# A change to a kernel

A Trainium2 kernel in raw Bass. Each change is traced through the code before it is run; then its result is given, and at the end why.

## The inputs

From the reference program:

~~~python
D_MODEL = 1024
BATCH = 1
SEQ = 256
DEPTH = 1
A_HEADS = 8
A_HEAD_DIM = 64
A_WIDTH = A_HEADS * A_HEAD_DIM
DILATED_PATTERNS = ((128, 1), (512, 4), (2048, 16))
BAND_BLOCK = 128
B_HEADS = 4
QK_NOPE_DIM = 128
QK_ROPE_DIM = 64
QK_HEAD_DIM = QK_NOPE_DIM + QK_ROPE_DIM
V_HEAD_DIM = 128
Q_LORA_RANK = 256
KV_LORA_RANK = 256
B_WIDTH = B_HEADS * V_HEAD_DIM
ROPE_THETA = 10000.0
Q_BLOCK = 128
MIX_WIDTH = A_WIDTH + B_WIDTH
IN_PROJ_WIDTH = 3 * A_WIDTH + Q_LORA_RANK + KV_LORA_RANK + QK_ROPE_DIM
NUM_BUCKETS = 32
MAX_DISTANCE = 2048
N_EXPERTS = 32
TOP_K = 4
D_FF = D_MODEL
SWIGLU_LIMIT = 7.0
SWIGLU_ALPHA = 1.702
EXPERT_BLOCK = 256
RMS_EPS = 1e-6
kernel_name = 'hybrid_dilated_mla_moe_block'
_drawn_inputs = setup_inputs
def setup_inputs(seed: int = 0) -> dict:
    key = jax.random.key(seed)
    ks = jax.random.split(key, 20)
    f32 = jnp.float32
    def nrm(k, shape, scale):
        return jax.random.normal(k, shape, f32) * scale
    def gain(k, shape):
        return 1.0 + 0.02 * jax.random.normal(k, shape, f32)
    L = DEPTH
    return {
        'x': nrm(ks[0], (BATCH, SEQ, D_MODEL), 1.0),
        'attn_norm_g': gain(ks[1], (L, D_MODEL)),
        'w_in': nrm(ks[2], (L, D_MODEL, IN_PROJ_WIDTH), D_MODEL ** -0.5),
        'a_q_norm_g': gain(ks[3], (L, A_HEAD_DIM)),
        'a_k_norm_g': gain(ks[4], (L, A_HEAD_DIM)),
        'rel_bias': nrm(ks[5], (NUM_BUCKETS, A_HEADS), 0.5),
        'q_a_norm_g': gain(ks[6], (L, Q_LORA_RANK)),
        'w_q_b': nrm(ks[7], (L, Q_LORA_RANK, B_HEADS * QK_HEAD_DIM), Q_LORA_RANK ** -0.5),
        'kv_a_norm_g': gain(ks[8], (L, KV_LORA_RANK)),
        'w_kv_b': nrm(ks[9], (L, KV_LORA_RANK, B_HEADS * (QK_NOPE_DIM + V_HEAD_DIM)), KV_LORA_RANK ** -0.5),
        'b_q_norm_g': gain(ks[10], (L, QK_HEAD_DIM)),
        'b_k_norm_g': gain(ks[11], (L, QK_HEAD_DIM)),
        'w_out': nrm(ks[12], (L, MIX_WIDTH, D_MODEL), MIX_WIDTH ** -0.5),
        'ffn_norm_g': gain(ks[13], (L, D_MODEL)),
        'router_w': nrm(ks[14], (L, D_MODEL, N_EXPERTS), D_MODEL ** -0.5),
        'router_b': nrm(ks[15], (L, N_EXPERTS), 0.01),
        'w_gate_up': nrm(ks[16], (L, N_EXPERTS, D_MODEL, 2 * D_FF), D_MODEL ** -0.5),
        'b_gate_up': nrm(ks[17], (L, N_EXPERTS, 2 * D_FF), 0.02),
        'w_down': nrm(ks[18], (L, N_EXPERTS, D_FF, D_MODEL), D_FF ** -0.5),
        'b_down': nrm(ks[19], (L, N_EXPERTS, D_MODEL), 0.02),
    }
def setup_inputs(seed=0):
    import zlib
    import numpy as np
    out = dict(_drawn_inputs(seed))
    spreads = {}
    factors = {'attn_norm_g': 3.108,
     'a_q_norm_g': 2.935,
     'a_k_norm_g': 6.662,
     'q_a_norm_g': 4.427,
     'b_q_norm_g': 3.984,
     'b_k_norm_g': 4.424,
     'b_gate_up': 5.194,
     'b_down': 21.341,
     'kv_a_norm_g': 3.209,
     'ffn_norm_g': 2.863,
     'router_b': 10.185}
    for name, (base, spread) in spreads.items():
        noise = np.random.default_rng([zlib.crc32(name.encode()), seed]).standard_normal(out[name].shape)
        drawn = base * np.exp(spread * noise) if base else spread * noise
        out[name] = jnp.asarray(drawn.astype(out[name].dtype))
    for name, factor in factors.items():
        out[name] = (out[name] * factor).astype(out[name].dtype)
    return out
~~~

## The kernel

This version passes the check below. Parts that the changes do not touch are left out, as marked.

~~~python
from contextlib import ExitStack
import numpy as np
import concourse.bass as bass
from concourse import mybir
F32 = mybir.dt.float32
BF16 = mybir.dt.bfloat16
I32 = mybir.dt.int32
ALU = mybir.AluOpType
ACT = mybir.ActivationFunctionType
AX = mybir.AxisListType.X
P = 128
SEQ, D = 256, 1024
TT = SEQ // P
KD = D // P
HALF = 512
# ... lines 16 to 22 left out
EXPERTS, TOP_K, FF = 32, 4, 1024
LIMIT, ALPHA = 7.0, 1.702
EPS = 1e-6
BUCKETS, MAX_DIST = 32, 2048
NEG = -1e30
LOW = -3e38
SLOT = 64
# ... lines 30 to 33 left out
NCHUNK, DCHUNK = 4, 2
def constants():
    eye = np.eye(P, dtype=np.float32)
    iota = np.tile(np.arange(1, 65, dtype=np.float32), (P, 1))
    before = np.triu(np.ones((P, P), np.float32), 1)
# ... lines 39 to 42 left out
    ang = np.arange(SEQ, dtype=np.float32)[:, None] * inv[None, :]
# ... lines 44 to 46 left out
    row = np.arange(P, dtype=np.float32)[:, None]
# ... lines 48 to 56 left out
    onehot = (bucket[None, :] == np.arange(BUCKETS)[:, None]).astype(np.float32)
    lnc = np.where(count > 0, np.log(np.maximum(count, 1)), NEG).astype(np.float32)
    c_rel = np.concatenate([onehot, np.tile(lnc, (BUCKETS, 1))], 1)
# ... lines 60 to 66 left out
    def at(self, name):
        return self.names.index(name) + 1
    def done(self, name, instruction):
        assert self.names[self.next] == name, (self.names[self.next], name)
        self.next += 1
        instruction.then_inc(self.sem, 1)
def layer_kernel(nc, x, attn_norm_g, w_in, a_q_norm_g, a_k_norm_g, rel_bias, q_a_norm_g, w_q_b, kv_a_norm_g,
                 w_kv_b, b_q_norm_g, b_k_norm_g, w_out, ffn_norm_g, router_w, router_b, w_gate_up, b_gate_up,
                 w_down, b_down, c_all, c_rel, out):
    with ExitStack() as ctx:
# ... lines 77 to 80 left out
        ring = sb("ring", [P, 2 * KD * 2 * FF])
        dring = sb("dring", [P, 2 * KD * D])
        GU = [ring[:, b * KD * 2 * FF:(b + 1) * KD * 2 * FF].rearrange("p (k n) -> p k n", k=KD) for b in range(2)]
        DN = [dring[:, b * KD * D:(b + 1) * KD * D].rearrange("p (k n) -> p k n", k=KD) for b in range(2)]
        late = dring[:, KD * D:]
        xs = late[:, 4096:6144].rearrange("p (t n) -> p t n", t=TT)
        hn = sb("hn", [P, TT, D])
        work = sb("work", [P, 4352])
        ident = sb("ident", [P, P])[:, :]
        iota = sb("iota", [P, 64])[:, :]
        eye3 = sb("eye3", [P, EXPERTS])[:, :]
        b_gu = sb("b_gu", [P, HALF])[:, :]
# ... lines 93 to 97 left out
        onehot = sb("onehot", [P, 2, SLOT])
# ... lines 99 to 116 left out
        zeros = y_flat[:, 0:HALF]
# ... lines 118 to 128 left out
        before, ones = gu_flat[:, 640:768], gu_flat[:, 768:896]
        row_id, expert_id = gu_flat[:, 896:897], gu_flat[:, 897:897 + EXPERTS]
        GROUPS = 4
        GROUP = KD * 2 * FF // GROUPS
# ... lines 133 to 141 left out
        T = ring[:, KD * 2 * FF:]
# ... lines 143 to 148 left out
        qTa = tcut(4 * SEQ).rearrange("p (h t) -> p h t", h=4)
        kTa = tcut(4 * SEQ).rearrange("p (h t) -> p h t", h=4)
        qTn = tcut(4 * SEQ).rearrange("p (h t) -> p h t", h=4)
        kTn = tcut(4 * SEQ).rearrange("p (h t) -> p h t", h=4)
        qTr = tcut(4 * SEQ)[:, 0:2 * SEQ].rearrange("p (h t) -> p h t", h=2)
        kTr = tcut(4 * SEQ)[:, 0:2 * SEQ].rearrange("p (h t) -> p h t", h=2)
        bias_a = tcut(A_HEADS * SEQ).rearrange("p (h t) -> p h t", h=A_HEADS)
# ... lines 156 to 159 left out
        assert t0 <= KD * 2 * FF
        rel_at = KD * CE_W - GROUP
        rel_tab = T[0:BUCKETS, rel_at:rel_at + 768]
        rel_rev = T[0:A_HEADS, rel_at + 768:rel_at + 1152]
        rel_sb = T[0:BUCKETS, rel_at + 1152:rel_at + 1160]
        xT = late[:, 6144:8192].rearrange("p (k t) -> p k t", k=KD)
        wqb = late[:, 0:1536].rearrange("p (k n) -> p k n", k=2)
        wkvb = late[:, 1536:3584].rearrange("p (k n) -> p k n", k=2)
        cT = xe_flat.rearrange("p (k t) -> p k t", k=4)
        prob = [work[:, 768:2304].rearrange("p (h k) -> p h k", h=12), late[:, 0:3072].rearrange("p (h k) -> p h k", h=12)]
        mixT = [late[:, 6144 + t * D:6144 + (t + 1) * D].rearrange("p (k t) -> p k t", k=KD) for t in range(TT)]
        h2T = [flat.rearrange("p (k t) -> p k t", k=KD) for flat in (xe_flat, y_flat)]
        sq = hn[:, :, :].rearrange("p t n -> p (t n)")
        probT0 = hn[:, :, :].rearrange("p t n -> p (t n)")
# ... lines 174 to 216 left out
        PAIR = 2 * SLOT
        FINE = 3
        y_out = ring[:, 0:2 * D].rearrange("p (t n) -> p t n", t=TT)
        bank = [ctx.enter_context(nc.psum_tensor(f"bank{i}", [P, HALF], F32)) for i in range(8)]
# ... lines 221 to 237 left out
        place_of = {(t, h): (n, j) for n, (t, hs) in heads_of.items() for j, h in enumerate(hs)}
        jobs += [(n, "dve", f"s{t}h{hs[-1]}") for n, (t, hs) in heads_of.items()]
        jobs += [("pV1", "act", "pV1")]
        jobs += [(f"P0{g}", "act", f"P0{g}") for g in range(3)]
        jobs += [("vA0", "act", "vA0"), ("vB0", "dve", "vB0")]
        jobs += [(f"P1{g}", "dve" if g % 2 else "act", f"P1{g}") for g in range(6)]
        jobs += [("vA1", "act", "vA1"), ("vB1", "dve", "vB1")]
        tail = {"oP00": 0, "oP10": 2, "hT00": 4, "oP01": 1, "hT10": 5, "oP11": 3, "hT01": 4, "lg0": 5, "rank0": 4, "lg1": 5, "hT11": 4, "rank1": 5}
        bank_at = [n % 8 for n in range(len(jobs))] + [(len(jobs) + n) % 8 for n in tail.values()]
        ps_gate, ps_up, ps_a, ps_b = (bank[(len(jobs) + n) % 8] for n in range(4, 8))
        jobs += [(n, "dve", n if n[:4] != "rank" else f"posr{n[4]}") for n in tail]
        tail_done = ("oP00", "oP10", "hT00", "oP01", "hT10", "hT01", "oP11a", "lg0", "oP11b", "rank0", "oP11", "hT11", "lg1", "rank1")
        job_at = {n: i for i, (n, _, _) in enumerate(jobs)}
        def bank_of(name):
            return bank[bank_at[job_at[name]]]
        gate_of, up_of, down_of = (ps_gate, ps_a), (ps_up, ps_b), (ps_up, ps_a)
        y_acc = [[bank_of(f"oP{t}{h}") for h in range(2)] for t in range(TT)]
        pe_steps, dve_steps, act_steps, pool_steps = sem("pe_steps"), sem("dve_steps"), sem("act_steps"), sem("pool_steps")
        def first_home(k):
            ps, k0 = (ps_gate, 0) if k < 2 else (ps_a, 2) if k < 6 else (ps_b, 6)
            return ps, (k - k0) * PAIR
        PE = Steps(pe_steps, list(first_done) + [n for n, _, _ in jobs[:-len(tail)] if n not in first_done] + list(tail_done) + ["cnt", "cum", "gateT", "table"])
        ACTS = Steps(act_steps,
                     ["sqx0", "sqx1"]
                     + [f"{n}{t}" for t in range(2) for n in ("pC", "pE", "pK", "sqc", "sqc_b", "sqe")]
                     + [f"{n}0" for n in ("qba", "qbb", "kva", "kvb", "sqq", "sqk", "pQ", "sqa")]
                     + [f"{n}1" for n in ("qba", "qbb", "kva", "kvb", "sqq", "sqk", "pQ", "sqa")]
                     + ["pV0"]
                     + [f"{n}{t}" for t in range(2) for n in ("tnk", "trq", "trk", "tak")]
                     + [f"e0{h}" for h in range(12)] + [f"e1{h}" for h in range(8)] + ["P00", "P01", "P02"]
                     + [f"e1{h}" for h in range(8, 12)] + ["pV1", "vA0", "P10", "P12", "P14", "vA1"]
                     + ["sq2_00", "sq2_10", "sq2_01", "hn0", "exp0", "sq2_11", "hn1", "exp1"])
        DVE = Steps(dve_steps,
                    ["busy", "gA", "xT00", "xT01", "rx0", "rel", "xT10", "xT11", "rx1", "rc0", "gB", "ga", "gb", "cT0", "rc1", "cT1"]
                    + [f"{n}{t}" for t in range(2) for n in ("sumq", "rq", "sumk", "addk", "rk", "sumA", "rAq", "rAk", "nscale", "kpe", "kscale")]
                    + [f"{n}{t}" for t in range(2) for n in ("tnq", "taq")]
                    + [f"s0h{h}" for h in range(0, 4)] + ["max00"] + [f"s0h{h}" for h in range(4, 8)] + ["max01"]
                    + [f"s0h{h}" for h in range(8, 12)] + ["max02"]
# ... lines 276 to 281 left out
                    + ["posr0", "sel00", "oP11", "hT11", "r21", "x_zero2", "lg1"]
# ... lines 283 to 293 left out
        ld = {n: sem("ld_" + n) for n in ("x0", "x0b", "x1", "g_attn", "gains", "ident", "const", "wCK0", "wCK1", "wCK2", "wCK3", "wCK4", "wCK6", "wQ", "wV", "lora", "rel", "small", "wout0", "wout1",
                                          "bias_a", "b_gu", "b_dn", "gain_pk")}
# ... lines 296 to 298 left out
        dn_loaded = [sem(f"dn_loaded{b}") for b in range(2)]
        gu_last = [[sem(f"gu_last{b}{c}") for c in range(NCHUNK)] for b in range(2)]
        gu_used, dn_used = sem("gu_used"), sem("dn_used")
        select_steps, sel_ready, onehot_ready = sem("select_steps"), sem("sel_ready"), sem("onehot_ready")
# ... lines 303 to 312 left out
        dn_last_loaded = [sem(f"dn_last_loaded{n}") for n in range(len(LAST_DOWN))]
        SEL_OPS = 4
        def fill(t, c, n=1):
            return t[:, c * (KD // NCHUNK):(c + n) * (KD // NCHUNK), :]
# ... lines 317 to 329 stand in the diff
        block = ctx.enter_context(nc.Block())
        @block.sync
        def _(sp):
            w_rows = w_in[0].rearrange("(k p) n -> p k n", p=P)
            w_out_rows = w_out[0].rearrange("(k p) n -> p k n", p=P)
            sp.dma_start(xs[:, 0, 0:HALF], x[0, 0:P, 0:HALF]).then_inc(ld["x0"], 16)
            sp.dma_start(xs[:, 0, HALF:D], x[0, 0:P, HALF:D]).then_inc(ld["x0b"], 16)
            for k, n in SLABS:
                sp.dma_start(w_ce[:, k:k + n], w_rows[:, k:k + n, C_COL:IN_W]).then_inc(ld[f"wCK{k}"], 16)
                sp.dma_start(w_k[:, k:k + n], w_rows[:, k:k + n, 512:1024]).then_inc(ld[f"wCK{k}"], 16)
                if k == 4:
                    sp.dma_start(xs[:, 1, :], x[0, P:SEQ, :]).then_inc(ld["x1"], 16)
            sp.dma_start(iota, c_all[:, P:P + 64]).then_inc(ld["const"], 16)
            sp.dma_start(eye3, c_all[:, P + 64:C_SMALL]).then_inc(ld["const"], 16)
            sp.dma_start(gu_flat[:, 0:C_ALL_W - C_SMALL], c_all[:, C_SMALL:]).then_inc(ld["const"], 16)
            sp.dma_start(wqb, w_q_b[0].rearrange("(k p) n -> p k n", p=P)).then_inc(ld["lora"], 16)
            sp.dma_start(wkvb, w_kv_b[0].rearrange("(k p) n -> p k n", p=P)).then_inc(ld["lora"], 16)
            sp.dma_start(w_q, w_rows[:, :, 0:512]).then_inc(ld["wQ"], 16)
            sp.dma_start(w_v, w_rows[:, :, 1024:1536]).then_inc(ld["wV"], 16)
            for j in range(4):
                sp.dma_start(b_gu[j * EXPERTS:(j + 1) * EXPERTS, :], b_gate_up[0][:, j * HALF:(j + 1) * HALF]).then_inc(ld["b_gu"], 16)
            sp.dma_start(w_out_sb[0], w_out_rows[:, :, 0:HALF]).then_inc(ld["wout0"], 16)
            sp.dma_start(w_out_sb[1], w_out_rows[:, :, HALF:D]).then_inc(ld["wout1"], 16)
            for g, done in ((3, "pE1"), (0, "pK1"), (1, "pQ1")):
                sp.wait_ge(pe_steps, PE.at(done))
                for c in chunks_of(g):
                    sp.dma_start(fill(GU[0], c), gu_dram(0, c)).then_inc(gu_loaded[0][c], 16)
            for g in range(GROUPS):
                if g == 0:
                    sp.wait_ge(dve_steps, DVE.at("max12"))
                if g == 2:
                    sp.wait_ge(pe_steps, PE.at("pV1"))
                    for c in chunks_of(2):
                        sp.dma_start(fill(GU[0], c), gu_dram(0, c)).then_inc(gu_loaded[0][c], 16)
                    sp.wait_ge(pe_steps, PE.at("vB1"))
                for c in chunks_of(g):
                    sp.dma_start(fill(GU[1], c), gu_dram(1, c)).then_inc(gu_loaded[1][c], 16)
            def first_down(b, c, k0, n):
                sp.dma_start(dn_fill(b, c)[:, k0:k0 + n, :], dn_dram(b, c)[:, k0:k0 + n, :]).then_inc(dn_loaded[b], 16)
            first_down(1, 0, 0, 4)
            sp.wait_ge(pe_steps, PE.at("oP10"))
            first_down(0, 0, 0, 4)
            sp.wait_ge(pe_steps, PE.at("oP01"))
            first_down(1, 1, 2, 1)
            sp.wait_ge(pe_steps, PE.at("oP11a"))
            first_down(0, 1, 0, 2)
            sp.wait_ge(act_steps, ACTS.at("hn0"))
# ... lines 377 to 383 left out
            sp.wait_ge(act_steps, ACTS.at("hn1"))
            sp.wait_ge(dve_steps, DVE.at("y_seed11"))
            first_down(1, 1, 1, 1)
            def expert(slot):
                if isinstance(slot, int):
                    return slot
                return sp.value_load(slot_e[0:1, bass.ds(slot, 1)], min_val=0, max_val=EXPERTS - 1)
            def fetch_first():
                e = [expert(b + 2) for b in range(2)]
                for c in range(NCHUNK):
                    sp.wait_ge(gu_first, c + 1)
                    sp.dma_start(fill(GU[0], c)[:, 0:1, :], gu_dram(e[0], c)[:, 0:1, :]).then_inc(gu_half, 16)
                    sp.wait_ge(gu_used, c + 1)
                    sp.dma_start(fill(GU[0], c)[:, 1:2, :], gu_dram(e[0], c)[:, 1:2, :]).then_inc(gu_loaded[0][c - c % 2], 16)
                for c in range(NCHUNK):
                    sp.wait_ge(gu_used, NCHUNK + c + 1)
                    sp.dma_start(fill(GU[1], c), gu_dram(e[1], c)).then_inc(gu_loaded[1][c - c % 2], 16)
                for n in range(2 * DCHUNK):
                    b, c = n // DCHUNK, n % DCHUNK
                    sp.wait_ge(dn_used, n + 1)
                    sp.dma_start(dn_fill(b, c), dn_dram(e[b], c)).then_inc(dn_loaded[b], 16)
            def fetch(i, fine):
                e = [expert(i * 2 + (b + 2)) for b in range(2)]
                m = 1 if fine else 2
                for b in range(2):
                    for c in range(0, NCHUNK, m):
                        sp.wait_ge(gu_used, i * (2 * NCHUNK) + (b * NCHUNK + c + m))
                        sp.dma_start(fill(GU[b], c, m), gu_dram(e[b], c, m)).then_inc(gu_loaded[b][c - c % 2], 16)
                for b in range(2):
                    if fine:
                        for c in range(DCHUNK):
                            sp.wait_ge(dn_used, i * (2 * DCHUNK) + (b * DCHUNK + c + 1))
# ... lines 416 to 422 stand in the diff
                    for c in range(NCHUNK):
                        sp.wait_ge(gu_used, i * (2 * NCHUNK) + (b * NCHUNK + c + 1))
                        sp.dma_start(fill(GU[b], c), gu_dram(e[b], c)).then_inc(gu_last[b][c], 16)
                for n, (b, r, rows) in enumerate(LAST_DOWN):
                    c, k = r // 4, r % 4
                    if k == 0:
                        sp.wait_ge(dn_used, i * (2 * DCHUNK) + b * DCHUNK + c + 1)
                    sp.dma_start(dn_fill(b, c)[:, k:k + rows, :], dn_dram(e[b], c)[:, k:k + rows, :]).then_inc(dn_last_loaded[n], 16)
# ... lines 431 to 439 left out
            for h in range(2):
                for t in range(TT):
                    sp.wait_ge(out_dve if h == 0 else out_ready, t + 1)
                    half = slice(h * HALF, (h + 1) * HALF)
# ... lines 444 to 446 left out
        def _(pe):
            def begin(name):
                n = job_at[name]
                last_here = [m for m in range(n) if bank_at[m] == bank_at[n]][-1:]
                for m in last_here:
# ... lines 452 to 454 left out
                    else:
                        pe.wait_ge(act_steps, ACTS.at(step))
# ... lines 457 to 460 left out
            keep_busy(HALF)
            keep_busy(3 * P)
            pe.wait_ge(ld["ident"], 16)
            pe.wait_ge(ld["g_attn"], 16)
            b = begin("gA")
            PE.done("gA", nc.tensor.transpose(b[:, 0:8], gr_a, ident[0:8, 0:8]))
            def turn_in(t):
                pe.wait_ge(ld[f"x{t}"], 16)
                for g in range(2):
# ... lines 470 to 472 left out
                    for j in range(4):
                        last = nc.tensor.transpose(b[:, j * P:(j + 1) * P], xs[:, t, (4 * g + j) * P:(4 * g + j + 1) * P], ident)
# ... lines 475 to 496 left out
            def turn_latent(t):
                b = begin(f"cT{t}")
                pe.wait_ge(act_steps, ACTS.at(f"pE{t}"))
                for j in range(4):
                    last = nc.tensor.transpose(b[:, j * P:(j + 1) * P], pr[:, t, C_COL + j * P:C_COL + (j + 1) * P], ident)
# ... lines 502 to 514 left out
            for k0, n in SLABS:
                slab(1, k0, n, banks)
                if k0 == 3:
                    pe.wait_ge(ld["gains"], 16 * GAIN_DMAS)
                    b = begin("gB")
                    PE.done("gB", nc.tensor.transpose(b[:, 0:16], gr, ident[0:16, 0:16]))
# ... lines 521 to 531 left out
            def turn(name, blocks):
                b = begin(name)
                for j, src in enumerate(blocks):
                    last = nc.tensor.transpose(b[:, j * P:(j + 1) * P], src, ident)
                PE.done(name, last)
            for t in range(TT):
                pe.wait_ge(act_steps, ACTS.at(f"qbb{t}"))
# ... lines 539 to 547 left out
            def scores(t, even, odd):
                nk = (t + 1) * P
                banks = {even: begin(even), odd: begin(odd)}
                pe.wait_ge(act_steps, ACTS.at(f"tak{t}"))
                pe.wait_ge(dve_steps, DVE.at(f"taq{t}"))
                last = {}
                for pair in zip(*(heads_of[n][1] for n in (even, odd))):
                    outs = [banks[place_of[t, h][0]][:, place_of[t, h][1] * nk:(place_of[t, h][1] + 1) * nk] for h in pair]
                    if pair[0] < A_HEADS:
                        for n, h, o in zip((even, odd), pair, outs):
                            r = slice(64 * (h % 2), 64 * (h % 2) + 64)
                            last[n] = nc.tensor.matmul(o, qTa[r, h // 2, t * P:(t + 1) * P], kTa[r, h // 2, 0:nk], start=True, stop=True)
                    else:
                        for h, o in zip(pair, outs):
                            nc.tensor.matmul(o, qTn[:, h - A_HEADS, t * P:(t + 1) * P], kTn[:, h - A_HEADS, 0:nk], start=True, stop=False)
                        for n, h, o in zip((even, odd), pair, outs):
                            g = h - A_HEADS
                            r = slice(64 * (g % 2), 64 * (g % 2) + 64)
# ... lines 566 to 574 left out
            project("pV1", 1, w_v, 512)
# ... lines 576 to 578 left out
            b = begin("vA0")
            for h in range(8):
                pe.wait_ge(act_steps, ACTS.at(f"P0{h // 4}"))
                last = nc.tensor.matmul(b[64 * (h % 2):64 * (h % 2) + 64, (h // 2) * P:(h // 2 + 1) * P], value(h, 0),
                                        probT0[:, h * P:(h + 1) * P], start=True, stop=True)
            PE.done("vA0", last)
            b = begin("vB0")
            pe.wait_ge(act_steps, ACTS.at("P02"))
# ... lines 587 to 598 left out
            pe.wait_ge(act_steps, ACTS.at("pV1"))
            b = begin("vA1")
            for j in range(4):
                if j % 2:
                    pe.wait_ge(dve_steps, DVE.at(f"P1{j}"))
                else:
                    pe.wait_ge(act_steps, ACTS.at(f"P1{j}"))
# ... lines 606 to 609 left out
            PE.done("vA1", last)
            b = begin("vB1")
            pe.wait_ge(act_steps, ACTS.at("P14"))
# ... lines 613 to 617 left out
            def out_project(t, g):
                pe.wait_ge(ld[f"wout{g}"], 16)
                pe.wait_ge(act_steps, ACTS.at(f"vA{t}"))
# ... lines 621 to 656 left out
            def gather(blocks):
                for k in blocks:
                    o = (ps_a if k < KD // 2 else ps_b)[:, (k % 4) * PAIR:(k % 4 + 1) * PAIR]
                    for t in range(TT):
                        last = nc.tensor.matmul(o, hn[:, t, k * P:(k + 1) * P], sel[:, t, :], start=t == 0, stop=t == TT - 1)
                return last
            def gather_first(blocks, t):
                for k in blocks:
                    ps, at = first_home(k)
                    last = nc.tensor.matmul(ps[:, at:at + PAIR], hn[:, t, k * P:(k + 1) * P], sel[:, t, :], start=False, stop=t == TT - 1,
                                            skip_group_check=True)
                return last
            pe.wait_ge(dve_steps, DVE.at("sel00"))
            pe.wait_ge(act_steps, ACTS.at("hn0"))
# ... lines 671 to 682 stand in the diff
            gather_first(range(2, 4), 1)
            def scatter():
                for t in range(TT):
# ... lines 686 to 703 stand in the diff
                gate_up_rows(b, range(c * KD // NCHUNK, (c + 1) * KD // NCHUNK)).then_inc(gu_used, 1)
            def gate_up(i, b, pieces, fine=False):
                for c in pieces:
# ... lines 707 to 724 left out
            def turn_hidden(n):
                pe.wait_ge(h_ready, n + 1)
                for c in range(4):
                    last = nc.tensor.transpose(ps_gate[:, c * P:(c + 1) * P], g_sb[:, c * P:(c + 1) * P], ident)
                last.then_inc(t_done, 1)
            def place_rows(i):
                pe.wait_ge(sel_ready, i * 2 + 1)
                pe.wait_ge(up_ready, i * 2 + 2)
                for t in range(TT):
                    last = nc.tensor.transpose(ps_b[:, t * P:(t + 1) * P], selG[:, t, :], ident)
                last.then_inc(gt_done, 1)
            def down(b):
                for c in range(DCHUNK):
                    for k in range(4):
                        o = k * P + c * SLOT
                        for h in range(2):
                            last = nc.tensor.matmul(down_of[b][64 * h:64 * h + 64, :], hT[:, o:o + SLOT], DN[b][:, c * 4 + k, h * HALF:(h + 1) * HALF],
                                                    start=c == 0 and k == 0, stop=c == DCHUNK - 1 and k == 3)
                    last.then_inc(dn_used, 1)
            def down_both(i, dn_count):
                pe.wait_ge(hT_ready, i * 2 + 1)
                pe.wait_ge(dn_loaded[0], dn_count)
# ... lines 747 to 755 left out
                pe.wait_ge(dn_loaded[1], dn_count + 16)
                down(1)
            def first_pair():
# ... lines 759 to 761 left out
                gather_first(range(4, 6), 1).then_inc(xet_done, 1)
                gather_first(range(6, KD), 1).then_inc(xet_done, 1)
# ... lines 764 to 774 left out
                for t in range(TT):
                    last = nc.tensor.transpose(gate_ps[:, t * P:(t + 1) * P], gate[:, t, :], ident)
# ... lines 777 to 791 left out
            def pair_of_experts(i, fine):
# ... lines 793 to 800 left out
                turn_hidden(i * 2)
                gate_up(i, 1, range(2, 4), fine)
                scatter()
                place_rows(i)
                down_both(i, i * 32 + 64 if fine else (i + 7) * 16)
            cnt_ps, cum_ps, table_ps = ps_b[0:EXPERTS, 0:1], ps_b[0:EXPERTS, 8:9], ps_b[:, 64:64 + 3 * MORE]
            gate_ps = ps_a[0:EXPERTS, 0:SEQ]
            pe.wait_ge(ld["b_gu"], 64)
            def last_pair(i):
                gate_up_last(i, 0, range(0, 2))
                pe.wait_ge(onehot_ready, i * 2 + 1)
                add_bias(0)
                gate_up_last(i, 0, range(2, 4))
                pe.wait_ge(y_ready, i * 2 + 1)
                scatter()
# ... lines 816 to 828 left out
            def down_last(b, rows, ps, h_sb):
                for r in rows:
                    c, k = r // 4, r % 4
                    for n, (piece_b, piece_r, _) in enumerate(LAST_DOWN):
# ... lines 833 to 835 left out
                    for h in range(2):
                        last = nc.tensor.matmul(ps[64 * h:64 * h + 64, :], h_sb[:, o:o + SLOT], DN[b][:, r, h * HALF:(h + 1) * HALF],
                                                start=r == 0, stop=r == KD - 1)
                if rows[-1] == KD - 1:
# ... lines 840 to 849 left out
            for h, copied in ((0, y_last0), (1, y_last1)):
                for q in range(2):
                    pe.wait_ge(copied, 2 + q)
                    cols = slice(q * 256, (q + 1) * 256)
                    for t in range(TT):
                        last = nc.tensor.matmul(y_acc[t][h][:, cols], GT[:, t * P:(t + 1) * P], y_sb[:, h, cols],
                                                start=False, stop=True, skip_group_check=True)
# ... lines 857 to 859 left out
        def _(act):
            def own(name):
                act.wait_ge(act_steps, ACTS.at(name))
            act.dma_start(ident, c_all[:, 0:P]).then_inc(ld["ident"], 16)
            act.dma_start(gr_a, attn_norm_g[0].rearrange("(k p) -> k p", p=P)).then_inc(ld["g_attn"], 16)
            def square_x(t):
# ... lines 866 to 868 left out
                ACTS.done(f"sqx{t}", nc.scalar.activation(sq[:, 0:D], xs[:, t, :], ACT.Square, scale=float(D) ** -0.5, accum_out=r_x[:, t:t + 1]))
# ... lines 870 to 886 left out
            def scaled(name, o, n, r):
                act.wait_ge(pe_steps, PE.at(name))
                ACTS.done(name, nc.scalar.activation(o, bank_of(name)[:, 0:n], ACT.Copy, scale=r))
# ... lines 890 to 894 left out
            def square_latent(t):
                own(f"pE{t}")
                for g, n in ((0, "sqc"), (1, "sqc_b")):
                    ACTS.done(f"{n}{t}", nc.scalar.activation(sq[:, 0:LORA], pr[:, t, C_COL + g * LORA:C_COL + (g + 1) * LORA], ACT.Square,
                                                              scale=float(LORA) ** -0.5, accum_out=r_c[:, t, g:g + 1]))
                    own(f"{n}{t}")
                ACTS.done(f"sqe{t}", nc.scalar.activation(sq[:, 0:ROPE], pr[:, t, KPE_COL:IN_W], ACT.Square, accum_out=s_kpe[:, t:t + 1]))
# ... lines 902 to 908 left out
            act.dma_start(bias_a, bass.AP(dram_bias, P - 1, [[A_HEADS * 384 - 1, P], [384, A_HEADS], [1, SEQ]])).then_inc(ld["bias_a"], 16)
            first_parts(1)
            square_latent(1)
            for t in range(TT):
# ... lines 913 to 922 left out
                ACTS.done(f"sqq{t}", nc.scalar.activation(sqw[:, 0:768], q_flat, ACT.Square))
                own(f"kvb{t}")
                ACTS.done(f"sqk{t}", nc.scalar.activation(sqw[:, 768:1280].rearrange("p (h n) -> p h n", h=4), kvb[:, t, :, 0:NOPE], ACT.Square))
# ... lines 926 to 929 left out
                ACTS.done(f"sqa{t}", nc.scalar.activation(sq[:, 0:1024], pr[:, t, 0:1024], ACT.Square))
            scaled("pV0", pr[:, 0, 1024:1536], 512, r_x[:, 0:1])
            def copied(name, o, i):
                act.wait_ge(pe_steps, PE.at(name))
                ACTS.done(name, nc.scalar.activation(o, i, ACT.Copy))
# ... lines 935 to 937 left out
            for t in range(TT):
                cols = slice(t * P, (t + 1) * P)
# ... lines 940 to 943 left out
            def exponentials(t, heads):
                for h in heads:
                    act.wait_ge(dve_steps, DVE.at(f"max{t}{h // 4}"))
                    ACTS.done(f"e{t}{h}", nc.scalar.activation(prob[t][:, h, :], prob[t][:, h, :], ACT.Exp, bias=n_max[:, t, h:h + 1],
# ... lines 948 to 952 left out
            exponentials(1, range(8, 12))
            scaled("pV1", pr[:, 1, 1024:1536], 512, r_x[:, 1:2])
            copied("vA0", mixT[0][:, 0:4, :], of("vA0"))
            for g in range(0, 6, 2):
                copied(f"P1{g}", probT1[g], bank_of(f"P1{g}")[:, :])
            copied("vA1", mixT[1][:, 0:4, :], of("vA1"))
            act.dma_start(ffn_gain_pk[:, :], ffn_norm_g[0].rearrange("(p k) -> p k", k=KD)).then_inc(ld["gain_pk"], 16)
            def square(t, g):
                act.wait_ge(dve_steps, DVE.at(f"oP{t}{g}"))
                half = slice(g * HALF, (g + 1) * HALF)
                ACTS.done(f"sq2_{t}{g}", nc.scalar.activation(hn[:, t, half], xs[:, t, half], ACT.Square, scale=float(D) ** -0.5,
                                                              accum_out=ss_2[:, t, g:g + 1]))
            def normalise(t):
                own(f"sq2_{t}1")
                act.wait_ge(pool_steps, POOL.at(f"p2{t}"))
                ACTS.done(f"hn{t}", nc.scalar.activation(hn[:, t, :].rearrange("p (k q) -> p k q", k=KD), xs[:, t, :].rearrange("p (q k) -> p k q", k=KD),
                                                         ACT.Copy, scale=r_2[:, t:t + 1]))
            def weights_of(t):
                act.wait_ge(dve_steps, DVE.at(f"nm1_{t}"))
                ACTS.done(f"exp{t}", nc.scalar.activation(ex[:, t, :], lg[:, t, 0:EXPERTS], ACT.Exp, bias=n_m1[:, t:t + 1]))
# ... lines 973 to 984 left out
            nc.scalar.activation(GT[0:EXPERTS, :], ps_a[0:EXPERTS, 0:SEQ], ACT.Copy).then_inc(y_ready, 1)
            def sigmoid(b, n):
                act.wait_ge(gate_ready, n + 1)
                nc.scalar.activation(gate_of[b][:, :], g_sb, ACT.Sigmoid, scale=ALPHA).then_inc(sig_ready, 1)
            def turned_hidden(n, o):
                act.wait_ge(t_done, n + 1)
                nc.scalar.activation(o, ps_gate[:, :], ACT.Copy).then_inc(hT_ready, 1)
            def rows_placed(i):
                act.wait_ge(gt_done, i + 1)
                nc.scalar.activation(GT, ps_b[:, 0:SEQ], ACT.Copy).then_inc(gt_ready, 1)
            def expert_rows(b, n):
                act.wait_ge(dn_used, (n + 1) * DCHUNK)
                for h in range(2):
                    last = nc.scalar.activation(y_sb[64 * b:64 * b + 64, h, :], down_of[b][64 * h:64 * h + 64, :], ACT.Copy)
# ... lines 999 to 1007 left out
            def last_pair(i):
# ... lines 1009 to 1014 left out
                nc.scalar.activation(y_sb[0:64, 0, :], ps_up[0:64, :], ACT.Copy).then_inc(y_last0, 1)
                act.wait_ge(dn_last, 2)
                for q in range(2):
                    cols = slice(q * 256, (q + 1) * 256)
                    nc.scalar.activation(y_sb[64:128, 0, cols], ps_b[0:64, cols], ACT.Copy).then_inc(y_last0, 1)
                for t in range(TT):
                    act.wait_ge(y_final, TT + t + 1)
                    nc.scalar.activation(y_out[:, t, HALF:D], y_acc[t][1][:, :], ACT.Copy).then_inc(out_ready, 1)
# ... lines 1023 to 1029 left out
        def _(dve):
# ... lines 1031 to 1033 left out
            def ps(name, rows=P):
                dve.wait_ge(pe_steps, PE.at(name))
                return bank_of(name)[0:rows, :]
            def mean(name, r, add, times):
                DVE.done(name, V.tensor_scalar(r, r, add, times, ALU.add, ALU.mult))
            def with_gain(name, o, at, n=4):
                src = ps(name)[:, 0:512].rearrange("p (k t) -> p k t", k=4)
# ... lines 1041 to 1043 left out
            DVE.done("gA", V.tensor_copy(gains[:, 0:8], ps("gA")[:, 0:8]))
# ... lines 1045 to 1048 left out
            def mean_x(t):
                dve.wait_ge(act_steps, ACTS.at(f"sqx{t}"))
                mean(f"rx{t}", r_x[:, t:t + 1], EPS, 1.0)
            def mean_latent(t):
                dve.wait_ge(act_steps, ACTS.at(f"sqc_b{t}"))
# ... lines 1054 to 1058 left out
            DVE.done("rel", V.tensor_tensor(rel_rev, ps("rel", A_HEADS)[:, 0:384], rel_tab[0:A_HEADS, 384:768], ALU.add))
# ... lines 1060 to 1062 left out
            DVE.done("gB", V.tensor_copy(gains[:, 8:24], ps("gB")[:, 0:16]))
# ... lines 1064 to 1069 left out
            for t in range(TT):
                dve.wait_ge(act_steps, ACTS.at(f"sqk{t}"))
# ... lines 1072 to 1079 left out
                dve.wait_ge(act_steps, ACTS.at(f"sqa{t}"))
# ... lines 1081 to 1095 left out
            for t in range(TT):
                cols = slice(t * P, (t + 1) * P)
                DVE.done(f"tnq{t}", V.tensor_scalar(qTn[:, :, cols], ps(f"tnq{t}").rearrange("p (h t) -> p h t", h=4), gain_b, None, ALU.mult))
                DVE.done(f"taq{t}", V.tensor_scalar(qTa[:, :, cols], ps(f"taq{t}").rearrange("p (h t) -> p h t", h=4), gain_a, None, ALU.mult))
            dve.wait_ge(ld["const"], 48)
            def masked(t, m):
                nk = (t + 1) * P
                for h in range(4 * m, 4 * m + 4):
                    n, j = place_of[t, h]
                    r = r_a[:, t, h:h + 1] if h < 8 else r_q[:, t, h - 8:h - 7]
                    add = bias_a[:, h, SEQ - nk:SEQ] if h < 8 else causal[:, SEQ - nk:SEQ]
                    DVE.done(f"s{t}h{h}", V.scalar_tensor_tensor(prob[t][:, h, :], ps(n)[:, j * nk:(j + 1) * nk], r, add, ALU.mult, ALU.add))
                own(f"s{t}h{4 * m + 3}")
                DVE.done(f"max{t}{m}", V.tensor_reduce(n_max[:, t, 4 * m:4 * m + 4], prob[t][:, 4 * m:4 * m + 4, :], AX, ALU.max, negate=True))
            def reciprocals(name, t, h0, n):
                dve.wait_ge(act_steps, ACTS.at(f"e{t}{h0 + n - 1}"))
                DVE.done(name, V.reciprocal(den[:, t, h0:h0 + n], den[:, t, h0:h0 + n]))
            def weighted(g):
                p = prob[1][:, 2 * g:2 * g + 2, :]
                DVE.done(f"n1{g}", V.tensor_tensor(p, p, den[:, 1, 2 * g:2 * g + 2].unsqueeze(2).to_broadcast([P, 2, SEQ]), ALU.mult))
            def mixed(t):
                DVE.done(f"vB{t}", V.tensor_copy(mixT[t][:, 4:8, :], ps(f"vB{t}").rearrange("p (h t) -> p h t", h=4)))
# ... lines 1118 to 1133 left out
            for g in range(1, 6, 2):
                DVE.done(f"P1{g}", V.tensor_copy(probT1[g], ps(f"P1{g}")))
            mixed(1)
            def residual(t, g):
                part = xs[:, t, g * HALF:(g + 1) * HALF]
                DVE.done(f"oP{t}{g}", V.tensor_tensor(part, ps(f"oP{t}{g}"), part, ALU.add))
            def seed(t, g):
                own(f"oP{t}{g}")
                DVE.done(f"y_seed{t}{g}", V.tensor_copy(y_acc[t][g][:, :], xs[:, t, g * HALF:(g + 1) * HALF]))
            def mean2(t):
                dve.wait_ge(act_steps, ACTS.at(f"sq2_{t}1"))
# ... lines 1145 to 1147 left out
            def logits(t):
                src = ps(f"lg{t}")
# ... lines 1150 to 1162 left out
            def take_tokens():
                for k0, ps, n in ((0, ps_a, 1), (4, ps_b, 2)):
                    yield n
                    V.tensor_tensor(xeT[:, k0:k0 + 4, :], ps[:, :].rearrange("p (k j) -> p k j", k=4),
                                    ffn_gain_pk[:, k0:k0 + 4].unsqueeze(2).to_broadcast([P, 4, PAIR]), ALU.mult).then_inc(xet_ready, 1)
            def place(t):
                src = ps(f"rank{t}")
# ... lines 1170 to 1182 left out
            dve.wait_ge(act_steps, ACTS.at("vA1"))
            own("vB1")
            for n, b in enumerate((ps_a, ps_b)):
# ... lines 1186 to 1198 left out
            DVE.done("x_zero2", V.memset(ps_gate[:, 0:2 * PAIR], 0.0))
# ... lines 1200 to 1204 left out
            def first_tokens(k0, n, done):
                ps, o = first_home(k0)
                V.tensor_tensor(xeT[:, k0:k0 + n, :], ps[:, o:o + n * PAIR].rearrange("p (k j) -> p k j", k=n),
                                ffn_gain_pk[:, k0:k0 + n].unsqueeze(2).to_broadcast([P, n, PAIR]), ALU.mult).then_inc(done, 1)
# ... lines 1209 to 1223 left out
            for t in range(TT):
                dve.wait_ge(act_steps, ACTS.at(f"exp{t}"))
# ... lines 1226 to 1271 left out
            def hidden(b, n):
                dve.wait_ge(gu_used, (n + 1) * NCHUNK)
                V.tensor_scalar(g_sb, gate_of[b][:, :], LIMIT, None, ALU.min).then_inc(gate_ready, 1)
                V.tensor_scalar(u_sb, up_of[b][:, :], LIMIT, -LIMIT, ALU.min, ALU.max).then_inc(up_ready, 1)
# ... lines 1276 to 1280 left out
                V.tensor_tensor(g_sb.rearrange("p (c q) -> p c q", c=4), gate_of[b][:, :].rearrange("p (q c) -> p c q", c=4),
# ... lines 1282 to 1303 left out
            for t in range(TT):
                dve.wait_ge(y_final, t + 1)
                V.tensor_copy(y_out[:, t, 0:HALF], y_acc[t][0][:, :]).then_inc(out_dve, 1)
        @block.gpsimd
        def _(pool):
# ... lines 1309 to 1326 left out
            for t in range(TT):
                root(f"pc{t}", r_c[:, t, :], 2, f"rc{t}")
                k = k_rot[:, t, :]
                pool.wait_ge(act_steps, ACTS.at(f"pE{t}"))
# ... lines 1331 to 1335 left out
            for t in range(TT):
                q = sq[:, 1024 + t * 512:1280 + t * 512].rearrange("p (h r) -> p h r", h=4)
                pool.wait_ge(act_steps, ACTS.at(f"qbb{t}"))
# ... lines 1339 to 1347 left out
            for b in range(2):
                G.tensor_copy(onehot[:, b, :], eye3[:, b:b + 1].to_broadcast([P, SLOT])).then_inc(onehot_ready, 1)
# ... lines 1350 to 1366 left out
            def select(b, n):
# ... lines 1368 to 1371 left out
                G.tensor_copy(slot_gate[b].unsqueeze(2), gate[:, :, bass.ds(e, 1)]).then_inc(select_steps, 1)
            def pair_of_experts(i):
                for b in range(2):
                    select(b, i * 2 + (b + 2))
                for b in range(2):
                    e = slot_expert(i * 2 + (b + 2))
                    pool.wait_ge(gu_used, i * (2 * NCHUNK) + (b + 1) * NCHUNK)
                    G.tensor_copy(onehot[:, b, :], eye3[:, bass.ds(e, 1)].to_broadcast([P, SLOT])).then_inc(onehot_ready, 1)
# ... lines 1380 to 1406 left out
~~~

## The check

Each version is built for the chip and then run in the instruction-level simulator with its race detector on. The run must end, and the outputs must be finite and agree with the reference within bounds. A version can fail by a data race, a semaphore race, a deadlock, NaN or inf, wrong values, a read of memory that it has not written, or a refusal by the build. The simulator fills memory that was never written with NaN and refuses most reads of bytes that still belong to an earlier tile.

## Change 1, to the kernel above

~~~diff
--- before.py
+++ after.py
@@ -317,13 +317,11 @@
         def gu_dram(e, c, n=1):
             w = w_gate_up[e] if isinstance(e, int) else w_gate_up[bass.ds(e, 1)].rearrange("a d f -> (a d) f")
             return w.rearrange("(p k) f -> p k f", k=KD)[:, c * (KD // NCHUNK):(c + n) * (KD // NCHUNK), :]
-        def dn_dram(e, c):
-            rows = FF // DCHUNK
-            w = w_down[e] if isinstance(e, int) else w_down[bass.ds(e, 1)].rearrange("a d f -> (a d) f")
-            return w[c * rows:(c + 1) * rows, :].rearrange("(p k) f -> p k f", p=P)
         def dn_whole(e):
             w = w_down[e] if isinstance(e, int) else w_down[bass.ds(e, 1)].rearrange("a d f -> (a d) f")
-            return w.rearrange("(c p k) f -> p c k f", c=DCHUNK, p=P)
+            return w.rearrange("(p k) f -> p k f", p=P)
+        def dn_dram(e, c):
+            return dn_whole(e)[:, c * (KD // DCHUNK):(c + 1) * (KD // DCHUNK), :]
         def dn_fill(b, c):
             return DN[b][:, c * (KD // DCHUNK):(c + 1) * (KD // DCHUNK), :]
         SLABS = ((0, 1), (1, 1), (2, 1), (3, 1), (4, 2), (6, 2))
@@ -416,7 +414,7 @@
                             sp.dma_start(dn_fill(b, c), dn_dram(e[b], c)).then_inc(dn_loaded[b], 16)
                     else:
                         sp.wait_ge(dn_used, i * (2 * DCHUNK) + (b + 1) * DCHUNK)
-                        sp.dma_start(DN[b].rearrange("p (c k) n -> p c k n", c=DCHUNK), dn_whole(e[b])).then_inc(dn_loaded[b], 16)
+                        sp.dma_start(DN[b], dn_whole(e[b])).then_inc(dn_loaded[b], 16)
             def fetch_last(i):
                 e = [expert(i * 2 + (b + 2)) for b in range(2)]
                 for b in range(2):
@@ -671,12 +669,13 @@
             gather_first(range(2, 6), 0)
             PE.done("lg1", logits(1, range(4, KD), b_lg1))
             gather_first(range(6, KD), 0)
+            pe.wait_ge(dve_steps, DVE.at("x_zero2"))
+            gather_first(range(0, 2), 0)
             b = begin("rank1")
             nc.tensor.matmul(b[:, 0:EXPERTS], ones, mask[:, 0, :], start=True, stop=False)
             pe.wait_ge(dve_steps, DVE.at("mask1"))
             PE.done("rank1", nc.tensor.matmul(b[:, 0:EXPERTS], before, mask[:, 1, :], start=False, stop=True))
-            pe.wait_ge(dve_steps, DVE.at("x_zero2"))
-            gather_first(range(0, 2), 0)
+            nc.tensor.matmul(ps_gate[:, 2 * PAIR:4 * PAIR], ident, hn[:, 0, 0:SEQ], start=True, stop=True, skip_group_check=True)
             pe.wait_ge(dve_steps, DVE.at("sel01"))
             pe.wait_ge(act_steps, ACTS.at("hn1"))
             gather_first(range(0, 2), 1).then_inc(xet_first_done, 1)
@@ -686,18 +685,22 @@
                     for h in range(2):
                         nc.tensor.matmul(y_acc[t][h][:, :], GT[:, t * P:(t + 1) * P], y_sb[:, h, :],
                                          start=False, stop=False, skip_group_check=True)
+            def half_columns(w, h):
+                return w.rearrange("p (q h c) -> p q h c", h=2, c=4)[:, :, h, :]
             def add_bias(b):
-                for u, ps in enumerate((gate_of[b], up_of[b])):
-                    for h in range(2):
-                        rows = slice((2 * u + h) * EXPERTS, (2 * u + h + 1) * EXPERTS)
-                        nc.tensor.matmul(ps[64 * h:64 * h + 64, :], onehot[rows, b, :], b_gu[rows, :], start=False, stop=False,
-                                         tile_position=(rows.start, 64 * h))
+                for part in range(2):
+                    for u, ps in enumerate((gate_of[b], up_of[b])):
+                        for h in range(2):
+                            rows = slice((2 * u + (part ^ h)) * EXPERTS, (2 * u + (part ^ h) + 1) * EXPERTS)
+                            to = slice((part ^ h) * 256, ((part ^ h) + 1) * 256)
+                            nc.tensor.matmul(ps[64 * h:64 * h + 64, to], onehot[rows, b, :], half_columns(b_gu[rows, :], h), start=False, stop=False,
+                                             tile_position=(rows.start, 64 * h), skip_group_check=True)
             def gate_up_rows(b, rows):
                 for k in rows:
                     for u, ps in enumerate((gate_of[b], up_of[b])):
                         for h in range(2):
                             last = nc.tensor.matmul(ps[64 * h:64 * h + 64, :], xeT[:, k, b * SLOT:(b + 1) * SLOT],
-                                                    GU[b][:, k, u * FF + h * HALF:u * FF + (h + 1) * HALF],
+                                                    half_columns(GU[b][:, k, u * FF:(u + 1) * FF], h),
                                                     start=k == 0, stop=k == KD - 1)
                 return last
             def gate_up_piece(b, c):
~~~

### Trace

1. The diff, hunk by hunk.
- `dn_whole` becomes `"(p k) f -> p k f"`, and `dn_dram` becomes a slice of it. It touches `w_down` rows and the `DN[b]` contents.
- `fetch`: the non-fine down load becomes `DN[b] <- dn_whole(e[b])`, on semaphore `dn_loaded[b]`.
- PE tail: the wait for `x_zero2` and `gather_first(range(0, 2), 0)` move ahead of `begin("rank1")`. After rank1 a new matmul writes `ps_gate[:, 2 * PAIR:4 * PAIR]` from `ident` and `hn[:, 0, 0:SEQ]`.
- `half_columns` is new. `add_bias` becomes eight 256-column matmuls, and `gate_up_rows` takes its moving operand through `half_columns`. Touched are the banks `ps_gate`, `ps_up`, `ps_a`, `ps_b`, and `b_gu` and `GU`.

2. Down rows. With `k` = 1024/128 = 8, partition p, row r of `DN[b]` now holds `w_down` row 8p + r. Chunk c takes r = 4c..4c+3, and `dn_fill(b, c)` covers the same r. `dn_whole` has shape [128, 8, 1024], equal to `DN[b]`. `first_down` slices `[:, k0:k0 + n, :]` on both sides alike, as does the `LAST_DOWN` loop with `k:k + rows`. Increments stay at 16 per DMA. Loads and destinations agree.

3. Does the hidden order match? `half_columns` splits 1024 columns as q=128, h=2, c=4, so column 4q + c of PSUM half h holds hidden unit 8q + 4h + c. `hidden` rearranges `"p (q c) -> p c q"`, and `turn_hidden` transposes 128-wide blocks, so hT partition q, block k, half h holds unit 8q + 4h + k. `down` uses `o = k * P + c * SLOT` with `DN[b][:, c * 4 + k, ...]`, whose partition q is row 8q + 4c + k. With c = h these agree: first q=0,h=0,k=0 is unit 0, a middle q=64,h=1,k=2 is 518, the last q=127,h=1,k=3 is 1023. The omitted last-pair lines define the `o` used by `down_last`; the printed rows r = 4c + k fit the same map.

4. Bias order. `b_gu` partition 32j + e holds columns j*512..j*512+511 of expert e, j = 2u + s. With s = `part ^ h`, the rows are those of j = 2u + s and `to` is columns 256s..256s+255. There `half_columns(b_gu[rows, :], h)` gives [32, 64, 4], column 8q' + 4h + c of that j. PSUM column 256s + 4q' + c stands for unit 8(64s + q') + 4h + c = 512s + 8q' + 4h + c. These agree. Over `part` 0 and 1 each h covers both s once, so all 512 columns receive the bias once. The operands have 256 output columns and 64 stationary columns, and row starts of 0, 32, 64 and 96, equal to `tile_position`. Stationary and moving operands start on the same partition.

5. Could two row tiles collide in one bank and quadrant? In part 0 gate partitions 0-63 come from row tile 0; in part 1 the same partitions come from row tile 32, four matmuls later and in other columns. The Trainium skill's PSUM page says that different row tiles must not access one bank at once and leaves that to software. The loop interleaves the other bank, but four matmuls are no stated ordering. On silicon this stays a possible hazard; the lines do not show that two such writes overlap in the simulator. It is left open as a lesser risk.

6. The moved wait: can it close a cycle? DVE's printed list has "oP11", "hT11", "r21", "x_zero2", "lg1". PE finishes oP11 and hT11 before lg1 (`tail_done`), and the moved wait stands after PE's lg1. The visible chain to `x_zero2` needs nothing from rank1. `begin("rank1")` also waits for the previous user of its bank: tail position 5 is `hT10`, `lg0`, `lg1`, `rank1`, so it waits for DVE's lg1, which follows x_zero2 anyway. No cycle.

7. Which bank does rank1 use? Position 5 is `ps_up`; `ps_gate` is position 4, last used by `hT11`. So moving the t=0 gather before rank1 does not put it under rank1's `start=True`. The inputs `sel00` and `hn0` are waited for above, by `pe.wait_ge(dve_steps, DVE.at("sel00"))` and `pe.wait_ge(act_steps, ACTS.at("hn0"))`. The move alone is sound.

8. The gather into `ps_gate`. `first_home(0)` gives `ps_gate` columns 0-127, and `first_home(1)` columns 128-255. DVE zeroes exactly `ps_gate[:, 0:2 * PAIR]`, columns 0-255. `gather_first` uses `start=False`: where a bit is set it adds to zero, and where clear it overwrites. Either way the t=0 product lands and its columns' bits become set. The t=1 pass relies on those bits to add.

9. The new matmul now falls between the two passes:
`nc.tensor.matmul(ps_gate[:, 2 * PAIR:4 * PAIR], ident, hn[:, 0, 0:SEQ], start=True, stop=True, skip_group_check=True)`.
Its operands are legal: `ident` is 128x128, the moving operand is 256 columns, `hn0` has been waited for, and DVE's hT11 read of the bank precedes `x_zero2`. It writes columns 256-511, disjoint from the gather. Does `start=True` reach beyond them? The Trainium skill's PSUM page states that a first matmul clears the written-bits of the whole 2 KiB bank in every quadrant that it writes, leaving the data. The output covers 128 partitions, so all four quadrants are hit, and columns 0-255 lose their bits.

10. What follows: `gather_first(range(0, 2), 1).then_inc(xet_first_done, 1)`, again `start=False`. Block 0 finds clear bits in columns 0-127 and overwrites; block 1 does the same in 128-255. The t=0 sums are discarded. PE matmuls write in issue order, so this is the same on every schedule. No printed line between restores the bits or repeats the t=0 pass.

11. Size of the error. `first_tokens` copies `ps_gate` into `xeT` for k = 0 and 1. For the first pair, experts 0 and 1, every slot whose token is among the first 128 gets its t=1 contribution, namely zero, in two of eight contraction blocks, so a quarter of the products in gate and up are missing. With top 4 of 32 and 256 tokens, about 32 tokens reach each expert, about half from t=0. Roughly 30 expert rows come out clearly wrong but finite, scaled by their router weights into the output. Blocks 2-7 live in `ps_a` and `ps_b` and are unharmed.

12. Remaining place: `gate_up_rows` keeps `start=k == 0` with the halves in distinct quadrants, 512 outputs per matmul, so its groups do not clear each other. The printed `last_pair` calls `add_bias` after pieces 0-1 have set the bits, so the bias adds there.

13. Weighing: the permutation of weights, hidden units and bias is consistent, and the moved wait is harmless. The row-tile spacing in `add_bias` is only possible trouble. The `start=True` filler inside an open accumulation in `ps_gate` is certain and silent: finite, wrong values from the first expert pair are forecast.

Verdict before the run: it gives wrong values (chance of passing: 4 in 100).

### Result

The version failed with a data race.

~~~text
PsumBankConflict: PSUM bank conflict (core 0): PE WRITE(bank2) and the earlier PE WRITE(bank2) both use PSUM bank 2, partitions 0-31, and nothing orders them: the earlier instruction is PE instruction #373 and engine PE is only synchronized with PE instructions through #358. PSUM collision: two Tensor Engine matmuls from different row tiles (stationary operands at SBUF partitions 0 and 32, tiling mode 32x64) write the same PSUM bank quadrant (partitions 0-63 and 0-63) without ordering. The PE array runs different row tiles of one tiling mode concurrently; on trn2 this is NRT error 1004 (PSUM_COLLISION) at 4 or more fp32 columns per matmul and silently wrong sums at 1-2 columns.
Prior Instruction I-1102 :  PE Matmult wait:S[onehot_ready]>=1 out=[dt.float32@bank2_set:[[512, 64], [1, 256]]] in=[dt.float32@b_gu_set:[[512, 32], [8, 64], [1, 4]], dt.float32@onehot_set:[[128, 32], [1, 64]]] start_tensor_calc=False stop_tensor_calc=False tile_size=(32, 64) tile_position=(0, 0) 
Current Instruction I-1106 :  PE Matmult out=[dt.float32@bank2_set+256:[[512, 64], [1, 256]]] in=[dt.float32@b_gu_set+16384:[[512, 32], [8, 64], [1, 4]], dt.float32@onehot_set+4096:[[128, 32], [1, 64]]] start_tensor_calc=False stop_tensor_calc=False tile_size=(32, 64) tile_position=(32, 0) 
~~~

## Trying a fix

Step 5 left this open. Prior I-1102 is PE instruction #373: row tile 0 adds `b_gu` rows 0-31 to bank2 columns 0-255, partitions 0-63. I-1106, four matmuls later, adds rows 32-63 (offset 16384 = 32 * 512) from row tile 32 to columns 256-511 of the same quadrants. PE is synchronized only through #358. The `part ^ h` loop set this off: each PSUM half now draws from two row tiles. A repair must give each bank quadrant one row tile. Permuting the columns in the `b_gu` load puts all 512 columns of half h into block 2u + h, so no new PE semaphore is needed. Separately, the `ps_gate` filler's `start=True` clears the open gather's written-bits (steps 9 and 10), so it becomes `start=False`.

~~~diff
--- before.py
+++ after.py
@@ -346,5 +346,6 @@
             sp.dma_start(w_v, w_rows[:, :, 1024:1536]).then_inc(ld["wV"], 16)
             for j in range(4):
-                sp.dma_start(b_gu[j * EXPERTS:(j + 1) * EXPERTS, :], b_gate_up[0][:, j * HALF:(j + 1) * HALF]).then_inc(ld["b_gu"], 16)
+                columns = b_gate_up[0][:, (j // 2) * FF:(j // 2 + 1) * FF].rearrange("e (q h c) -> e q h c", h=2, c=4)[:, :, j % 2, :]
+                sp.dma_start(b_gu[j * EXPERTS:(j + 1) * EXPERTS, :].rearrange("e (q c) -> e q c", c=4), columns).then_inc(ld["b_gu"], 16)
             sp.dma_start(w_out_sb[0], w_out_rows[:, :, 0:HALF]).then_inc(ld["wout0"], 16)
             sp.dma_start(w_out_sb[1], w_out_rows[:, :, HALF:D]).then_inc(ld["wout1"], 16)
@@ -676,5 +677,5 @@
             pe.wait_ge(dve_steps, DVE.at("mask1"))
             PE.done("rank1", nc.tensor.matmul(b[:, 0:EXPERTS], before, mask[:, 1, :], start=False, stop=True))
-            nc.tensor.matmul(ps_gate[:, 2 * PAIR:4 * PAIR], ident, hn[:, 0, 0:SEQ], start=True, stop=True, skip_group_check=True)
+            nc.tensor.matmul(ps_gate[:, 2 * PAIR:4 * PAIR], ident, hn[:, 0, 0:SEQ], start=False, stop=True, skip_group_check=True)
             pe.wait_ge(dve_steps, DVE.at("sel01"))
             pe.wait_ge(act_steps, ACTS.at("hn1"))
@@ -689,11 +690,9 @@
                 return w.rearrange("p (q h c) -> p q h c", h=2, c=4)[:, :, h, :]
             def add_bias(b):
-                for part in range(2):
-                    for u, ps in enumerate((gate_of[b], up_of[b])):
-                        for h in range(2):
-                            rows = slice((2 * u + (part ^ h)) * EXPERTS, (2 * u + (part ^ h) + 1) * EXPERTS)
-                            to = slice((part ^ h) * 256, ((part ^ h) + 1) * 256)
-                            nc.tensor.matmul(ps[64 * h:64 * h + 64, to], onehot[rows, b, :], half_columns(b_gu[rows, :], h), start=False, stop=False,
-                                             tile_position=(rows.start, 64 * h), skip_group_check=True)
+                for u, ps in enumerate((gate_of[b], up_of[b])):
+                    for h in range(2):
+                        rows = slice((2 * u + h) * EXPERTS, (2 * u + h + 1) * EXPERTS)
+                        nc.tensor.matmul(ps[64 * h:64 * h + 64, :], onehot[rows, b, :], b_gu[rows, :], start=False, stop=False,
+                                         tile_position=(rows.start, 64 * h))
             def gate_up_rows(b, rows):
                 for k in rows:
~~~

Each bank half now receives its bias from one row tile, with column 4q + c holding unit 8q + 4h + c. The load still makes four DMAs, so `ld["b_gu"]` still reaches 64; its source runs shrink to 16 bytes, 256 per engine when 16 engines share a DMA. The filler keeps the t=0 sums and leaves finite residue only in columns 256-511, which the gate group's first matmul overwrites. Remaining risks are another reader of `b_gu` in left-out lines and their hidden order. Chance of passing: 87 in 100.

The patched version passed the check.

The run confirms only that the patched version passes the check; it was not run on a chip. The patch cures the bank conflict and gives up the split `add_bias` for a permuted load. "A repair must give each bank quadrant one row tile" is too strong: a semaphore wait for the first part's completion, placed before the second part, would order them too. "The gate group's first matmul" is two, one per half. No run tested the filler hunk alone.

## Why change 1 failed

The deciding rule is in the message and on the Trainium skill's PSUM page: different row tiles must not write one bank quadrant at the same time, and software must order them. Before the change, the two row tiles of each bank wrote partitions 0-63 and 64-127, so they shared no quadrant. A chip would likely be harmed (not run): the page measured error 1004 at 4 or more columns, here 256.

The trace in hindsight. Step 5 reached the exact pair and then set it aside with "the lines do not show that two such writes overlap in the simulator". The test was inverted: the check fails on two conflicting accesses that nothing orders, a PSUM bank conflict among them. The printed `add_bias` has no wait inside, and the rule that step 5 cited leaves ordering to software. Step 13 repeated the mistake by calling it "only possible trouble" and ranking it below the filler.

Steps 9 and 10 remain sound by the PSUM page. The filler's wrong values would appear only at the output comparison; the race stopped the failing run before that, so their effect on the outputs was not seen. The forecast in step 13 and the verdict therefore named a failure that the check did not report. The patched version does not have this second fault: its filler uses `start=False`.

To carry over. When a change alters which row tiles small matmuls use or where they write, list for every PSUM bank and quadrant the row tile of each write; two different row tiles of one tiling mode there are a conflict unless a wait or an explicit drain before the later write covers the completion of the earlier one, even in disjoint columns and several matmuls apart.
